# A change to a kernel

A Trainium2 kernel in raw Bass. Each change is traced through the code before it is run; then its result is given, and at the end why.

## The inputs

From the reference program:

~~~python
D_MODEL = 1024
BATCH = 1
SEQ = 512
DEPTH = 1
POOL_WINDOWS = (2, 4, 8, 16)
POOL_GROUPS = len(POOL_WINDOWS)
POOL_GROUP_W = 128
POOL_W = POOL_GROUPS * POOL_GROUP_W
N_HEADS = 8
HEAD_DIM = 64
N_KV_GROUPS = 2
HEADS_PER_GROUP = N_HEADS // N_KV_GROUPS
ATTN_W = N_HEADS * HEAD_DIM
KV_W = N_KV_GROUPS * HEAD_DIM
N_KV_SLOTS = 6
N_NSA_BRANCHES = 3
CMP_BLOCK = 32
CMP_STRIDE = 16
CMP_HIDDEN = 128
SEL_BLOCK = 64
N_SELECT = 16
WINDOW = 512
QUERY_CHUNK = 16
ROPE_THETA = 500000.0
ROT_DIM = HEAD_DIM // 4
N_MERGE = 2
D_FF = 2816
CONV_WIDTH = 3
IN_W = POOL_W + ATTN_W + N_KV_SLOTS * KV_W + N_HEADS * N_NSA_BRANCHES + N_MERGE * D_MODEL
RMS_EPS = 1e-6
NEG_INF = -1e30
SEL_FORCE = 1e9
DEPTH_2 = 2
CHUNK = 64
Q_BLOCK = 128
EPS = 1e-6
GLA_HEADS = 4
GLA_DK = 64
GLA_DV = 128
GLA_RANK = 16
GLA_TAU = 16.0
DSA_HEADS = 4
DSA_HD = 128
IDX_HEADS = 8
IDX_HD = 64
TOPK_MAX = 256
DIFF_HEADS = 4
DIFF_HD = 64
BR_W = 512
N_BRANCH = 3
N_IN = int(sum(SIZES))
F32 = jnp.float32
def setup_inputs(seed=0):
    out = dict(first_inputs(seed))
    for name, value in second_inputs(seed + 1).items():
        if name != "x":
            out[name + "_2"] = value
    return out
def setup_inputs(seed=0):
    import zlib
    import numpy as np
    out = dict(_drawn_inputs(seed))
    spreads = {}
    factors = {'q_norm_g': 8.0,
     'k_norm_g': 8.0,
     'conv_b': 8.0,
     'norm_g_2': 2.858,
     'gla_ba_2': 2.958,
     'gla_norm_g_2': 7.579,
     'dsa_qn_g_2': 8.0,
     'dsa_kn_g_2': 8.0,
     'diff_qn_g_2': 8.0,
     'diff_kn_g_2': 8.0,
     'diff_lq1_2': 3.294,
     'diff_lk1_2': 8.0,
     'diff_lk2_2': 8.0}
    for name, (base, spread) in spreads.items():
        noise = np.random.default_rng([zlib.crc32(name.encode()), seed]).standard_normal(out[name].shape)
        drawn = base * np.exp(spread * noise) if base else spread * noise
        out[name] = jnp.asarray(drawn.astype(out[name].dtype))
    for name, factor in factors.items():
        out[name] = (out[name] * factor).astype(out[name].dtype)
    return out
~~~

## The kernel

This version passes the check below. Parts that the changes do not touch are left out, as marked.

~~~python
from contextlib import ExitStack
import numpy as np
import concourse.bass as bass
from concourse import mybir
F32 = mybir.dt.float32
F32R = mybir.dt.float32r
BF16 = mybir.dt.bfloat16
I32 = mybir.dt.int32
ALU = mybir.AluOpType
ACT = mybir.ActivationFunctionType
AX = mybir.AxisListType
P = 128
S = 512
D = 1024
KT = D // P
QT = S // P
# ... lines 17 to 39 left out
V_QG, V_KG = 124, 125
# ... lines 41 to 45 left out
C_ID, C_ONE, C_SUF = 0, 128, 256
C_INVF, C_IND, C_CNT = 384, 392, 394
C_VALID, C_EPS, C_ONES1, C_S128, C_S64 = 458, 459, 460, 461, 462
C_LINIT, C_1ML = 463, 465
# ... lines 50 to 55 left out
PI_HI = float(np.float32(201 / 32))
PI_MID = float(np.float32(np.floor((TWO_PI - 201 / 32) * 2**20) / 2**20))
PI_LO = float(np.float32(TWO_PI - 201 / 32 - np.floor((TWO_PI - 201 / 32) * 2**20) / 2**20))
ROUND = float(1.5 * 2**23)
TAKEN = -3e38
# ... lines 61 to 69 stand in the diff
    for name, n, per in sections:
        at[name] = (c, n, t, per)
# ... lines 72 to 79 stand in the diff
POS2, CHUNKS2, TILES2 = positions(BLOCK2)
CHUNKS = CHUNKS1 + LAYERS * CHUNKS2
assert CHUNKS % 2 == 0
def section(name, l=None):
    if l is None:
        return POS1[name]
    c, n, t, per = POS2[name]
    return CHUNKS1 + CHUNKS2 * l + c, n, TILES1 + TILES2 * l + t, per
def two_block_kernel(nc, x_in, pos_in, w_in, vec_in, cst_in, msk_in, cmpw_in, small_in, out):
    with ExitStack() as ctx:
        def sb(name, shape, dt):
            return ctx.enter_context(nc.sbuf_tensor(name, shape, dt))
        def sem(name):
            return ctx.enter_context(nc.semaphore(name))
        xT = sb("xT", [P, KT, S], F32)
# ... lines 95 to 102 left out
        work = sb("work", [P, 15360], F32)
# ... lines 104 to 106 left out
        work_r = nc.alloc_sbuf_tensor_at("work_r", [P, 15360], F32R, offset=work_at)
        vec, cst, msk = sb("vec", [P, NVEC], F32), sb("cst", [P, NCST], F32), sb("msk", [P, NMSK], BF16)
# ... lines 109 to 114 stand in the diff
        po = [ctx.enter_context(nc.psum_tensor(f"po{i}", [P, S], F32)) for i in range(2)]
        def wv(at, *dims):
            n = int(np.prod(dims))
            v = work[:, at:at + n]
            if len(dims) == 2:
                v = v.rearrange("p (a b) -> p a b", a=dims[0])
            elif len(dims) == 3:
                v = v.rearrange("p (a b c) -> p a b c", a=dims[0], b=dims[1])
            return v
# ... lines 124 to 133 left out
        def con(c, n=1):
            return cst[:, c:c + n]
        ident, ones, suf = (con(c, P) for c in (C_ID, C_ONE, C_SUF))
# ... lines 137 to 139 left out
        mm_done, a_free = sem("mm_done"), sem("a_free")
        evac = sem("evac")
# ... lines 142 to 150 left out
        xg_hi, xg_lo = sem("xg_hi"), sem("xg_lo")
# ... lines 152 to 161 left out
        tr_done, pt_hi, pt_lo, pv_done = sem("tr_done"), sem("pt_hi"), sem("pt_lo"), sem("pv_done")
# ... lines 163 to 167 left out
        part_hi = sem("part_hi")
        ff_conv, ff_sig, ff_prod, ff_hi = sem("ff_conv"), sem("ff_sig"), sem("ff_prod"), sem("ff_hi")
# ... lines 170 to 176 stand in the diff
        lam_in, lam_sum, lam_exp = sem("lam_in"), sem("lam_sum"), sem("lam_exp")
        o_done, pool_out = sem("o_done"), sem("pool_out")
        wa2_hi, wa2_lo, alr_split = sem("wa2_hi"), sem("wa2_lo"), sem("alr_split")
        wa2_in, z_done, g_exp, g_la = sem("wa2_in"), sem("z_done"), sem("g_exp"), sem("g_la")
        la_split = sem("la_split")
        suf_done, decayed, kdec_ready = sem("suf_done"), sem("decayed"), sem("kdec_ready")
# ... lines 183 to 191 left out
        o_turned, o_sq, o_sum, o_gated = sem("o_turned"), sem("o_sq"), sem("o_sum"), sem("o_gated")
        go_out, y_scaled, gates_in = sem("go_out"), sem("y_scaled"), sem("gates_in")
# ... lines 194 to 214 left out
        def dve_conv(dve, c, slot):
            dve.wait_ge(w_hi, c + 1)
            nc.vector.tensor_tensor(wlo[:, slot, :], wraw[:, slot, :], whi[:, slot, :].bitcast(F32),
                                    ALU.subtract).then_inc(w_lo, 1)
# ... lines 219 to 223 left out
        def high_first(pe, c, out_ap, steps, moving, start, stop):
            for n, (w, act_, ready) in enumerate(steps):
                ready()
                for part in range(2):
                    pair = (act_[part], w[0]) if moving else (w[0], act_[part])
                    nc.tensor.matmul(out_ap, *pair, start=(start and n == 0 and part == 0), stop=False)
            pe.wait_ge(w_lo, c + 1)
            for n, (w, act_, _) in enumerate(steps):
                pair = (act_[0], w[1]) if moving else (w[1], act_[0])
                last = nc.tensor.matmul(out_ap, *pair, start=False, stop=(stop and n == len(steps) - 1))
            return last
        def weights(slot, kt, cols):
            return [w[:, slot, 0:kt * cols].rearrange("p (k n) -> p k n", k=kt) for w in (whi, wlo)]
# ... lines 237 to 240 left out
        def pe_fm(pe, name, l, h, kt, cols, ready=None, late=None, only=None, first=0, chunks=2):
            c0, n, t0, per = section(name, l)
            par0, slot0 = par_of(name, l)
            def body(j):
                for k in range(min(chunks, n)):
# ... lines 246 to 248 left out
                    wh, wl = weights(slot, kt, cols)
# ... lines 250 to 289 left out
        def pe_tm(pe, name, l, cols):
            c0, n, t0, per = section(name, l)
            par0, slot0 = par_of(name, l)
            for k in range(n):
                slot = (slot0 + k) % 2
                pe.wait_ge(w_lo, c0 + k + 1)
                wh, wl = weights(slot, KT, 256)
# ... lines 297 to 304 left out
        def pe_tile_part(pe, name, l, n, part, parts):
            c0, _, t0, per = section(name, l)
            par0, slot0 = par_of(name, l)
            k, m = n // per, n % per
            if part == 0:
                pe.wait_ge(w_hi, c0 + k + 1)
                pe.wait_ge(evac, t0 + n - 1)
            wh, wl = weights((slot0 + k) % 2, KT, 256)
            size = KT // parts
            cc = slice(m * P, m * P + P)
            last = high_first(pe, c0 + k, pp[(par0 + n) % 2][:, :], [
                ((wh[:, x, cc], wl[:, x, cc]), (hhi[:, x, :], hlo[:, x, :]), lambda: None)
                for x in range(part * size, part * size + size)], False, part == 0, part == parts - 1)
            if part == parts - 1:
                last.then_inc(mm_done, 1)
        def par_of(name, l):
            c, _, t, _ = section(name, l)
            return t % 2, c % 2
        def act_tiles(act, name, l, evacuate, only=None):
            c0, n, t0, per = section(name, l)
            par0, slot0 = par_of(name, l)
            def body(j):
                for k in range(min(2, n)):
                    for m in range(per):
                        t = t0 + (2 * j + k) * per + m
                        act.wait_ge(mm_done, t + 1)
                        evacuate(pp[(par0 + k * per + m) % 2], (2 * j + k) * per + m, m).then_inc(evac, 1)
                    act_next(act, name, l, c0 + 2 * j + k, (slot0 + k) % 2)
            if only is not None:
                body(only)
            else:
                pairs(act, max(1, n // 2), body, peel=is_last(name, l))
        def is_last(name, l):
            return name == "wout2" and l == LAYERS - 1
        def act_next(act, name, l, c, slot):
            if not is_last(name, l) or c + 2 < CHUNKS:
                act_conv(act, c + 2, slot)
        def dve_next(dve, name, l, after=None):
# ... lines 343 to 399 left out
        def pe_sums(pe, n):
            if n == 0:
                pe.wait_ge(sq_two, 1)
                pe.wait_ge(const_in, 16)
            else:
                pe.wait_ge(sq_acc, 7 * (n + 1))
            if n < 2:
                last = nc.tensor.matmul(ps[0][:, :], ones, squares(n, 0), start=True, stop=True)
            else:
                for i in range(QT):
                    last = nc.tensor.matmul(ps[0][:, i:i + 1], squares(n, 0)[:, P * i:P * i + P], ones[:, 0:1],
                                            start=(i == 0), stop=(i == QT - 1))
            last.then_inc(ss_done, 1)
        def pe_raw(pe, n, name, l, j, step, width=P):
            c0, _, t0, per = section(name, l)
# ... lines 415 to 420 left out
            wh, wl = weights((slot0 + k) % 2, KT, 256)
            cc = slice(m * P, m * P + width)
            if m == 0 and step == 0:
# ... lines 424 to 427 left out
                pe.wait_ge(xg_lo, KT * n + KT)
# ... lines 429 to 438 left out
            last.then_inc(mm_done, 1)
# ... lines 440 to 447 left out
        def act_root(act, n):
            act.wait_ge(ss_done, n + 1)
            if n < 2:
                nc.scalar.activation(squares(n, 0), ps[0][:, :], ACT.Abs_reciprocal_sqrt, bias=con(C_EPS)).then_inc(root_ready, 1)
                return
            nc.scalar.activation(stat[:, 40:44], ps[0][:, 0:QT], ACT.Sqrt, bias=con(C_EPS)).then_inc(root_ready, 1)
        def act_swap(act, n, k):
            if k < KT - 1:
                act.wait_ge(h_free, 7 * n + k + 1)
            else:
                act.wait_ge(mm_done, swap_tile(n) + 1)
# ... lines 459 to 469 left out
        def dve_inverse(dve, n):
# ... lines 471 to 481 left out
            make_diag(wv(norm_at(n, 3), QT, P), stat[:, 44:48]).then_inc(inv_ready, 1)
        def dve_normed(dve, n):
            if n >= 2:
                dve.wait_ge(inv_spread, n - 1)
            for k in range(KT):
                nc.vector.scalar_tensor_tensor(out=normed(n, k), in0=xT[:, k, :], scalar=gain(n, k), in1=ps[1][:, :],
                                               op0=ALU.mult, op1=ALU.mult).then_inc(t_ready, 1)
        def dve_swap(dve, n):
            for k in range(KT):
# ... lines 491 to 496 stand in the diff
        q_tm, tm_sq = xT[:, 0:4, :], [xT[:, 4 + b, :] for b in range(2)]
        v_f, g_f = wv(6144, 4, 256), wv(7168, 4, 24)
# ... lines 499 to 551 left out
        yr = [rv(0, 4, S), rv(2048, 4, S)]
# ... lines 553 to 562 left out
        iw_f, ik_f = wv(14592, 4, 8), wv(14624, S)
# ... lines 564 to 567 left out
        o_tm, osq_f = xT[:, 4:8, :], wv(14848, S)
        p2_f = [wv(14592, P), wv(13568, 256), wv(14080, 384), wv(13568, S)]
        gate_c = [xT[:, j, :] for j in range(4)] + [wv(4096 + 512 * j, S) for j in range(4)]
        a_f, z_a, br2_f, gsq_f = wv(4096, 4, S), wv(8192, 4, S), wv(12288, 2, S), wv(13312, S)
# ... lines 572 to 582 stand in the diff
            return wv(10240 + 512 * x, S) if x < 4 else wv(13312 + 512 * (x - 4), S)
        nmx = [stat[:, 4 * b:4 * b + 4] for b in range(2)]
        rsum = [stat[:, 8 + 4 * b:12 + 4 * b] for b in range(2)]
        rcp = [stat[:, 16 + 4 * b:20 + 4 * b] for b in range(2)]
# ... lines 587 to 797 left out
        def copy_to(dst, func=ACT.Copy, **kw):
            return lambda bank, n, m: nc.scalar.activation(tile(dst, n), bank[:, :], func, **kw)
# ... lines 800 to 822 left out
        def pe_branch(pe, name, l, operand, ready, chunks=None, tiles=range(4)):
            c0, n, t0, per = section(name, l)
            par0, slot0 = par_of(name, l)
            for k in chunks or range(n):
                pe.wait_ge(w_hi, c0 + k + 1)
                wh, wl = weights((slot0 + k) % 2, 4, 512)
# ... lines 829 to 841 left out
        def act_out(act, name, l, dst, norm):
            c0, _, t0, _ = section(name, l)
# ... lines 844 to 854 left out
        def dve_out(dve, name, l, src, norm):
            c0, _, t0, _ = section(name, l)
# ... lines 857 to 872 left out
        def dve_add_x(dve, src, n, t):
            dve.wait_ge(evac, t + 1)
            nc.vector.tensor_tensor(tile(xT, n), tile(xT, n), tile(src, n), ALU.add).then_inc(x_ready, 1)
        def y_rows(g):
            return slice(64 * g, 64 * g + 64)
# ... lines 878 to 881 left out
        def pe_tm_tile(pe, name, l, n, first=0, end=KT, ready=None):
            c0, _, t0, _ = section(name, l)
            par0, slot0 = par_of(name, l)
            k, i = n // QT, n % QT
            if i == 0:
                pe.wait_ge(w_lo, c0 + k + 1)
            pe.wait_ge(evac, t0 + n - 1)
            wh, wl = weights((slot0 + k) % 2, KT, 256)
            tt = slice(i * P, i * P + P)
            for x in range(first, end):
                if ready is not None:
                    ready(x)
                last = three(pp[(par0 + n) % 2][:, 0:256], (hhi[:, x, tt], hlo[:, x, tt]), (wh[:, x, :], wl[:, x, :]),
                             x == 0, x == KT - 1)
            if end == KT:
                last.then_inc(mm_done, 1)
        def act_tm_tile(act, name, l, n, dst, func=ACT.Copy, convert=True):
            c0, _, t0, _ = section(name, l)
            par0, slot0 = par_of(name, l)
            act.wait_ge(mm_done, t0 + n + 1)
            src = pp[(par0 + n) % 2][:, 0:256]
            if len(dst.shape) == 3:
                src = src.rearrange("p (h d) -> p h d", h=2)
            nc.scalar.activation(dst, src, func).then_inc(evac, 1)
            if n % QT == QT - 1 and convert:
                act_next(act, name, l, c0 + n // QT, (slot0 + n // QT) % 2)
        def wide_bank(name, l, i):
            par0, _ = par_of(name, l)
            return po[i] if name in FOUR_BANKS and i < 2 else pp[(par0 + i) % 2]
        def pe_wide(pe, name, l, p, first=0, end=4, ready=None):
            c0, _, t0, _ = section(name, l)
            _, slot0 = par_of(name, l)
            four = name in FOUR_BANKS
            i, half = (IN_FOUR if four else IN_TWO)[p]
            if first == 0:
                if i == 0:
# ... lines 918 to 926 stand in the diff
            if end == 4 and half == 1:
                last.then_inc(mm_done, 1)
            if end == 4 and half == 0 and i == QT - 1:
                last.then_inc(a_free, 1)
        def act_wide(act, name, l, i, dst, func=ACT.Copy):
            act.wait_ge(mm_done, section(name, l)[2] + i + 1)
            src = wide_bank(name, l, i)[:, :]
            if len(dst.shape) == 3:
                src = src.rearrange("p (h d) -> p h d", h=4)
            nc.scalar.activation(dst, src, func).then_inc(evac, 1)
        def act_after_first(act, name, l):
            act.wait_ge(a_free, 1 if l is None else 2 + len(WIDE) * l + WIDE.index(name))
            act_next(act, name, l, section(name, l)[0], par_of(name, l)[1])
        def act_after_second(act, name, l):
            act_next(act, name, l, section(name, l)[0] + 1, (par_of(name, l)[1] + 1) % 2)
# ... lines 942 to 954 left out
        def act_t(act, n, dst, bank, gain):
            act.wait_ge(t_done, n + 1)
            nc.scalar.activation(dst, bank[:, :], ACT.Copy, scale=gain).then_inc(t_hi, 1)
        def dve_t(dve, n, parts, bank, gain):
            dve.wait_ge(t_hi, n + 1)
            nc.vector.scalar_tensor_tensor(out=parts[1], in0=bank[:, :], scalar=gain, in1=parts[0].bitcast(F32),
                                           op0=ALU.mult, op1=ALU.subtract).then_inc(t_lo, 1)
# ... lines 962 to 1014 left out
        def act_relu(act, l, p):
            i, e = 1 + p // 4, 24 * l + 2 * p
            for g in range(2):
# ... lines 1018 to 1020 left out
                nc.scalar.activation(relu_f[(e + g) % 4][:, 0:P * (i + 1)], dot_bank(p, g)[:, 0:P * (i + 1)], ACT.Relu,
                                     scale=inv8[:, i:i + 1]).then_inc(ix_relu, 1)
# ... lines 1023 to 1111 left out
            return po[1] if s < 2 else po[0]
        T_LAYER = 24
# ... lines 1114 to 1134 stand in the diff
            for p in range(8):
                pe_wide(pe, "bv", l, p)
            pe_fm(pe, "bgate", l, h, KT, 256)
            for n in range(3):
                pe_tile_part(pe, "bz", l, n, 0, 1)
            tb, v0, u0 = T_LAYER * l, U1 + 8 * l, U1 + 12 * l
# ... lines 1141 to 1143 left out
            pe_tile_part(pe, "bz", l, 3, 0, 1)
            pe.wait_ge(ix_relu, 24 * l + 24)
            for s in range(4 + 1):
                if s < 4:
                    pe.wait_ge(t_lo, tb + 2 * s + 2)
                for i in range(QT):
# ... lines 1150 to 1166 left out
                    if s < 3 and i == 2:
                        if s > 0:
                            pe.wait_ge(t_lo, tb + 2 * s + 3)
# ... lines 1170 to 1178 left out
            tb, v0 = tb + 8, v0 + 4
# ... lines 1180 to 1184 left out
            for s in range(4 + 1):
                if s < 4:
                    pe.wait_ge(t_lo, tb + 2 * s + 2)
                for i in range(QT):
                    for kb in diff_values(s, 0) if i == 0 else ():
                        pe_pv_tm(pe, v0 + s - 2, s - 2, kb, po[s % 2])
                    if s < 4:
                        for row in diff_rows(s, i):
# ... lines 1193 to 1199 stand in the diff
                        if kb == 0 and s == 4:
                            pe.wait_ge(o_turned, 4 * l + 2)
                        pe_pv_tm(pe, v0 + s - 1, s - 1, kb, po[(s - 1) % 2])
# ... lines 1203 to 1208 left out
                    if s < 3 and i == 2:
                        if s > 0:
                            pe.wait_ge(t_lo, tb + 2 * s + 3)
                        pe_t(pe, key_bank(s), ck_tm[:, s + 1, :])
# ... lines 1213 to 1222 stand in the diff
            for i in range(QT):
# ... lines 1224 to 1237 stand in the diff
                for i in range(QT):
                    nc.tensor.matmul(po[0][:, 8 * hp + 2 * i:8 * hp + 2 * i + 2], la_f[:, i, hp * P:hp * P + P],
                                     con(C_IND, 2), start=True, stop=True)
# ... lines 1241 to 1245 left out
            pe_branch(pe, "cbr", l, lambda k: yr, lambda k, x: pe.wait_ge(t_lo, tb + 8 + x + 1))
            pe.wait_ge(kdec_ready, l + 1)
# ... lines 1248 to 1277 left out
            pe_branch(pe, "abr", l, lambda k: ya, lambda k, x: pe.wait_ge(t_lo, tb + 12 + x + 1))
            pe_fm(pe, "wout2", l, mr, KT, 256, lambda x: pe.wait_ge(m_lo, 4 + KT * l + x + 1),
                  late=(range(6), range(6, 8)))
            if l == LAYERS - 1:
# ... lines 1282 to 1303 stand in the diff
            nc.scalar.activation(ikr[0], ik_f, ACT.Copy).then_inc(part_hi, 1)
            query_high(2)
            for k in range(KT):
                act_swap(act, n0, k)
# ... lines 1308 to 1318 left out
            for x in range(4):
                nc.scalar.activation(xT[:, 4 + x, :], q_tm_l[:, x, :], ACT.Square).then_inc(ln_sq, 1)
# ... lines 1321 to 1324 left out
            for x in range(4):
                nc.scalar.activation(xT[:, x, :], k_tm_l[:, x, :], ACT.Square).then_inc(ln_sq, 1)
# ... lines 1327 to 1331 left out
            nc.scalar.activation(ln_root[:, 0:32], ln_ss[:, 0:32], ACT.Sqrt, scale=1.0 / P,
                                 bias=con(C_EPS)).then_inc(ln_rt, 1)
            act_tiles(act, "bgate", l, copy_to(merged, ACT.Sigmoid))
            tb, v0, u0 = T_LAYER * l, U1 + 8 * l, U1 + 12 * l
            c0, _, t0, _ = section("bz", l)
            par0, slot0 = par_of("bz", l)
            for n in range(4):
# ... lines 1339 to 1341 left out
                act.wait_ge(mm_done, t0 + n + 1)
                nc.scalar.activation(z_b[:, n, :], pp[(par0 + n) % 2][:, :], ACT.Silu).then_inc(evac, 1)
                if n % 2 == 1:
                    act_next(act, "bz", l, c0 + n // 2, (slot0 + n // 2) % 2)
            for s in range(4 + 1):
                for i in range(QT):
                    if s < 4:
                        if i == 0 and s >= 2:
                            act.wait_ge(tr_done, 4 * (v0 + s - 2) + 4)
                        act_exp(act, u0 + s, i, p_of(P_DSA, s % 2))
                    if s >= 1:
                        if i == 0:
                            act.wait_ge(pv_done, v0 + s - 2)
# ... lines 1355 to 1360 left out
                    t, half = IN_TWO[p]
# ... lines 1362 to 1370 left out
            act.wait_ge(pv_done, v0 + 3)
# ... lines 1372 to 1382 left out
            nc.scalar.activation(ln_root, ln_ss, ACT.Sqrt, scale=1.0 / 64, bias=con(C_EPS)).then_inc(ln_rt, 1)
            act_after_first(act, "cz", l)
            for i in range(2):
                act_wide(act, "cz", l, i, z_c[:, i, :], ACT.Silu)
            tb, v0 = tb + 8, v0 + 4
            act_t(act, tb, qr[0][0], ps[0], col(V_CQ + l))
# ... lines 1389 to 1394 stand in the diff
                for i in range(QT):
                    if s < 4:
                        if i == 0 and s >= 2:
                            act.wait_ge(tr_done, 4 * (v0 + s - 2) + 4)
# ... lines 1399 to 1406 left out
                    if s < 3 and i == 2:
                        act_t(act, tb + 2 * s + 3, kr[(s + 1) % 2][0], key_bank(s), col(V_CK + l))
                    if s < 4 and i % 2 == 1:
                        m = 2 * s + i // 2
                        act.wait_ge(mm_done, t0 + m + 1)
# ... lines 1412 to 1445 stand in the diff
            nc.scalar.activation(dec_f, po[0][:, 0:16].rearrange("p (a b) -> p a b", a=2), ACT.Exp,
                                 scale=1.0 / 16)
            act.drain().then_inc(decayed, 1)
            act_branch(act, "cbr", l, POST_BR(l, 1), br2_f)
            for c in range(8 + 1):
                t, half = IN_TWO[c] if c < 8 else (0, 0)
                if c == 1:
                    act.wait_ge(post, POST_BR(l, 2))
                    act.dma_start(xT[:, :, :], out).then_inc(x_back, 16)
# ... lines 1455 to 1468 left out
            nc.scalar.activation(ln_root[:, 0:16], ln_ss[:, 0:16], ACT.Sqrt, scale=1.0 / P,
                                 bias=con(C_EPS)).then_inc(ln_rt, 1)
            def gate(bank, n, m):
                return nc.scalar.activation(gate_a[n], bank[:, :], ACT.Sigmoid)
            act_tiles(act, "agate", l, gate, only=0)
            for x in range(4):
                act_t(act, tb + 12 + x, ya[0][:, x, :], D_BANKS[x], col(V_GLA + l))
            act_tiles(act, "agate", l, gate, only=1)
# ... lines 1477 to 1484 left out
            else:
                c0, _, t0, _ = section("wout2", l)
                par0, slot0 = par_of("wout2", l)
                for n in range(KT - 1):
                    act.wait_ge(mm_done, t0 + n + 1)
                    nc.scalar.activation(prod_f[:, n, :], pp[(par0 + n) % 2][:, :], ACT.Copy).then_inc(evac, 1)
# ... lines 1491 to 1494 left out
        def act_o(act, t):
            for g in range(2):
                act.wait_ge(o_done, 2 * t + g + 1)
                nc.scalar.activation(q_f[y_rows(g), t, :], po[g][y_rows(g), :], ACT.Copy).then_inc(o_out, 1)
        def act_y(act, n, x0, x1):
            for x in range(x0, x1):
                act.wait_ge(y_ready, 4 * n + x + 1)
                nc.scalar.activation(yr[0][:, x, :], z_b[:, x, :], ACT.Copy).then_inc(part_hi, 1)
# ... lines 1503 to 1511 left out
        def dve_branch(dve, name, l, b, also=None):
            c0, n, t0, per = section(name, l)
            _, slot0 = par_of(name, l)
            for k in range(n):
# ... lines 1516 to 1521 left out
                dve_conv(dve, c0 + k + 2, (slot0 + k) % 2)
        def dve_layer(dve, l):
# ... lines 1524 to 1556 stand in the diff
            dve_topk(dve, 1)
            dve_sums(dve, 16 * l + 4, 1, lambda x: xT[:, x, :], ln_ss[:, 16:32])
            dve.drain().then_inc(ln_sum, 1)
# ... lines 1560 to 1567 left out
            tb, v0, u0 = T_LAYER * l, U1 + 8 * l, U1 + 12 * l
# ... lines 1569 to 1612 left out
            tb, v0 = tb + 8, v0 + 4
            dve_t(dve, tb, qr[0], ps[0], col(V_CQ + l))
            dve_t(dve, tb + 1, kr[0], ps[1], col(V_CK + l))
            for s in range(4 + 1):
                for i in range(QT):
                    if s < 4:
# ... lines 1619 to 1626 left out
                        if s == 0 and i == 0:
                            for row in range(3):
                                dve_combine(dve, l, s, row)
                            cz = section("cz", l)[0] + 1
# ... lines 1631 to 1638 left out
                        dve_o_diff(dve, l, s - 2)
                    if 0 < s < 3 and i == 1:
# ... lines 1641 to 1669 stand in the diff
                nc.vector.tensor_scalar(a, pt[x][:, :], 0.0, None, ALU.min)
            dve.drain()
            nc.vector.tensor_tensor(la_f, la_f, za_f, ALU.subtract).then_inc(g_la, 1)
            nc.vector.tensor_copy(sufr, suf)
            dve.drain()
            la = la_f.rearrange("p a b -> p (a b)")
            nc.vector.tensor_scalar(la_r[0], la, 1.0 / 16, None, ALU.mult)
# ... lines 1677 to 1685 stand in the diff
            for c in range(8):
                dve.wait_ge(u_done, 8 * l + c // 4 * 4 + 4)
# ... lines 1688 to 1706 left out
            for i in range(QT):
                dve.wait_ge(o_gated, 8 * l + 4 + i + 1)
# ... lines 1709 to 1722 left out
            else:
                c0, _, t0, _ = section("wout2", l)
# ... lines 1725 to 1729 left out
                dve.wait_ge(mm_done, t0 + KT)
# ... lines 1731 to 1739 left out
        def dve_y_dsa(dve, l, s):
            dve.wait_ge(pv_done, U1 + 8 * l + s + 1)
            nc.vector.tensor_tensor(z_b[:, s, :], po[s % 2][:, :], z_b[:, s, :], ALU.mult).then_inc(y_ready, 1)
        def dve_o_diff(dve, l, s):
            dve.wait_ge(pv_done, U1 + 8 * l + 4 + s + 1)
            nc.vector.tensor_tensor(o_tm[:, s, :].rearrange("p (a d) -> p a d", a=QT),
                                    po[s % 2][:, :].rearrange("p (a d) -> p a d", a=QT),
                                    r1[s % 2].unsqueeze(2).broadcast_to([P, QT, P]), ALU.mult).then_inc(o_turned, 1)
# ... lines 1748 to 1751 left out
        def pool_layer(pool, l):
            p0 = PART1 + PART_LAYER * l
            v0 = U1 + 8 * l
# ... lines 1755 to 2698 left out
        def _(pool):
# ... lines 2700 to 2756 left out
        def _(sp):
            for what, a, b in FRONT[1:]:
# ... lines 2759 to 2761 left out
                else:
                    sp.dma_start(xT[:, a:b, :], x_in[:, a:b, :]).then_inc(x_in_sem[(0, 1, 2, 2, 3, 3, 4, 4)[a]], 16)
# ... lines 2764 to 2772 left out
            for k in range(3):
                sp.wait_ge(x_ready, 5 * KT + 2 * k + 2)
                sp.dma_start(out[:, 2 * k:2 * k + 2, :], xT[:, 2 * k:2 * k + 2, :]).then_inc(out_done, 16)
            sp.wait_ge(x_ready, 5 * KT + 7)
            sp.dma_start(out[:, 6, :], xT[:, 6, :]).then_inc(out_done, 16)
            sp.wait_ge(x_half, 4)
            sp.dma_start(out[:, 7, HALVES[0]], xT[:, 7, HALVES[0]]).then_inc(out_done, 16)
            sp.wait_ge(x_ready, 6 * KT)
            sp.dma_start(out[:, 7, HALVES[1]], xT[:, 7, HALVES[1]]).then_inc(out_done, 16)
# ... lines 2782 to 2785 left out
def _stream(a):
    chunks = []
    def put(m):
        t = _tiles(m)
        c = np.zeros((P, CHUNK), np.float32)
        c[:, :t.shape[1] * t.shape[2]] = t.reshape(P, -1)
        chunks.append(c)
    def columns(m, width=256):
        for c in range(0, m.shape[1], width):
            put(m[:, c:c + width])
    def rows(m):
        put(m[0:512])
        put(m[512:1024])
# ... lines 2799 to 2806 left out
    put(np.pad(np.tile(w[:, 1792:1816], 2), ((0, 0), (0, 208))))
    columns(w[:, 1816:3864])
    nsa_out = a["w_nsa_out"][0].reshape(2, 4, 64, D).transpose(1, 0, 2, 3).reshape(512, D)
    for m, half in ((a["w_pool_out"][0], 0), (a["w_pool_out"][0], 1), (nsa_out, 1), (nsa_out, 0)):
# ... lines 2811 to 2814 left out
    for n in ROUNDS:
        for f in range(first, first + n):
            put(np.concatenate([up[:, f * P:f * P + P], up[:, D_FF + f * P:D_FF + f * P + P]], axis=1))
        columns(down[first * P:(first + n) * P])
        first += n
# ... lines 2820 to 2827 stand in the diff
        rows(w[:, 2576:3088])
        columns(gate[:, 1024:2048])
        columns(w[:, 3672:4184])
        rows(w[:, 4184:4696])
        rows(w[:, 4696:5208])
        rows(w[:, 5208:5720])
# ... lines 2834 to 2840 stand in the diff
        rows(w[:, 1040:1552])
        columns(gate[:, 0:1024])
        columns(br[0], 512)
        columns(a["w_out_2"][l])
# ... lines 2845 to 2901 left out
def kernel(**inputs):
# ... lines 2903 to 2912 left out
    arrays = {
# ... lines 2914 to 2919 left out
        "cmp_w1": np.ascontiguousarray(w1.reshape(P, 32, P)),
        "small": np.ascontiguousarray(np.concatenate([
# ... lines 2922 to 2928 stand in the diff
    two_block_kernel(nc, *args)
    r = run_bass_kernel_spmd(nc, [arrays], core_ids=[0])
    y = r.results[0]["out_t"]
    return np.ascontiguousarray(y.transpose(1, 0, 2).reshape(D, S).T)[None]
~~~

## The check

Each version is built for the chip and then run in the instruction-level simulator with its race detector on. The run must end, and the outputs must be finite and agree with the reference within bounds. A version can fail by a data race, a semaphore race, a deadlock, NaN or inf, wrong values, a read of memory that it has not written, or a refusal by the build. The simulator fills memory that was never written with NaN and refuses most reads of bytes that still belong to an earlier tile.

## Change 1, to the kernel above

~~~diff
--- before.py
+++ after.py
@@ -61,9 +61,9 @@
 BLOCK1 = [("u", 2, 2), ("cmp", 1, 2), ("q", 2, 2), ("ksw", 1, 4), ("vsw", 1, 4), ("nsag", 1, 1),
           ("mg", 8, 2), ("merge1", 4, 4), ("wout", 4, 2),
           ("up0", 8, 2), ("down0", 4, 2), ("up1", 8, 2), ("down1", 4, 2), ("up2", 6, 2), ("down2", 4, 2)]
-BLOCK2 = [("ikg", 1, 1), ("iq", 2, 2), ("bq", 2, 2), ("bk", 2, 2), ("bv", 2, 2), ("bgate", 4, 2), ("bz", 2, 2),
+BLOCK2 = [("gki", 2, 2), ("iq", 2, 2), ("bq", 2, 2), ("bk", 2, 2), ("bv", 2, 2), ("bgate", 4, 2), ("bz", 2, 2),
           ("cq", 2, 2), ("ck", 2, 2), ("cv", 2, 2), ("bbr", 2, 4), ("cz", 2, 2), ("cgate", 4, 2),
-          ("gk", 1, 4), ("gv", 2, 2), ("gq", 1, 2), ("cbr", 2, 4), ("gz", 2, 2), ("agate", 4, 2), ("abr", 2, 4),
+          ("gv", 2, 2), ("gq", 1, 2), ("cbr", 2, 4), ("gz", 2, 2), ("agate", 4, 2), ("abr", 2, 4),
           ("wout2", 4, 2)]
 def positions(sections):
     at, c, t = {}, 0, 0
@@ -72,8 +72,10 @@
         c += n
         t += n * per
     return at, c, t
-WIDE = ("bq", "bk", "bv", "cq", "ck", "cv", "cz", "gv", "gz")
-FOUR_BANKS = ("q", "bq", "bk", "bv", "cz")
+WIDE = ("gki", "bq", "bk", "bv", "cq", "ck", "cv", "cz", "gv", "gz")
+KI = 344
+KI_IK, KI_ALR, KI_IW = 256, 320, 336
+FOUR_BANKS = ("q", "gki", "bq", "bk", "bv", "cz")
 IN_FOUR = [(i, half) for half in range(2) for i in range(QT)]
 IN_TWO = [(2 * pair + i, half) for pair in range(2) for half in range(2) for i in range(2)]
 POS1, CHUNKS1, TILES1 = positions(BLOCK1)
@@ -109,6 +111,8 @@
         stat = sb("stat", [P, 64], F32)
         nst = sb("nst", [P, 240], F32)
         alr_f = sb("alr_f", [P, S], F32)
+        gki = sb("gki", [P, QT, KI], F32)
+        wa2_f = sb("wa2_f", [P, 256], F32)
         pp = [ctx.enter_context(nc.psum_tensor(f"pp{i}", [P, S], F32)) for i in range(2)]
         ps = [ctx.enter_context(nc.psum_tensor(f"ps{i}", [P, S], F32)) for i in range(2)]
         pt = [ctx.enter_context(nc.psum_tensor(f"pt{i}", [P, S], F32)) for i in range(2)]
@@ -170,7 +174,7 @@
         ff_lo = sem("ff_lo")
         sum_made, sum_high, sum_low, a_split = sem("sum_made"), sem("sum_high"), sem("sum_low"), sem("a_split")
         seven_done, seven_kept, seven_read = sem("seven_done"), sem("seven_kept"), sem("seven_read")
-        iw_turned, iw_kept = sem("iw_turned"), sem("iw_kept")
+        ik_turned, ik_out = sem("ik_turned"), sem("ik_out")
         ix_parts, ix_done, ix_relu = sem("ix_parts"), sem("ix_done"), sem("ix_relu")
         x_ready = sem("x_ready")
         y_ready, y_lo, m_lo = sem("y_ready"), sem("y_lo"), sem("m_lo")
@@ -491,6 +495,8 @@
                 dve.wait_ge(nrm_hi, KT * n + k + 1)
                 nc.vector.tensor_tensor(hlo[:, k, :], normed(n, k), hhi[:, k, :].bitcast(F32),
                                         ALU.subtract).then_inc(nrm_lo, 1)
+        def x_raw(pe, n):
+            return lambda x: pe.wait_ge(xg_lo, KT * n + x + 1)
         def h_ready(pe, n):
             return lambda x: pe.wait_ge(nrm_lo, KT * n + x + 1)
         u_f, q_f, kcv_f, k_tm = wv(0, 4, S), wv(2048, 4, S), wv(4096, 2, S), wv(5120, 4, 256)
@@ -572,11 +578,11 @@
         gate_a = [wv(6144 + 512 * j, S) for j in range(4)] + [wv(10240 + 512 * j, S) for j in range(4)]
         ya = [rv(7168 + 2048 * y, 4, S) for y in range(2)]
         gq_f, kd_f, za_f, la_f = wv(6144, 2, S), wv(7168, 4, 256), wv(8192, 4, 256), wv(9216, 4, 256)
-        gv_f, gk_f = wv(10240, 4, S), wv(13824, 4, 256)
+        gv_f, gk_f = wv(10240, 4, S), gki[:, :, 0:256]
         alr_s, wa2_s = rv(9216, S), rv(9728, 256)
         st_f = [wv(12288 + 256 * b, 2, P) for b in range(4)]
         la_r, sufr = [rv(4096 + 1024 * y, 1024) for y in range(2)], rv(6144, P)
-        dec_f, wa2_f = wv(14848, 2, 8), wv(12288, 256)
+        dec_f = wv(14848, 2, 8)
         ln_ss, ln_root, ln_inv = nst[:, 0:64], nst[:, 104:168], nst[:, 168:232]
         r1 = [nst[:, 232 + 4 * b:236 + 4 * b] for b in range(2)]
         def sq_c(x):
@@ -918,9 +924,10 @@
                     pe.wait_ge(w_hi, c0 + half + 1)
                 if half == 0:
                     pe.wait_ge(evac, t0 + i - (3 if four else 1))
-            wh, wl = weights((slot0 + half) % 2, 4, 512)
+            width = KI if name == "gki" else 512
+            wh, wl = weights((slot0 + half) % 2, 4, width)
             tt = slice(i * P, i * P + P)
-            last = high_first(pe, c0 + half, wide_bank(name, l, i)[:, :], [
+            last = high_first(pe, c0 + half, wide_bank(name, l, i)[:, 0:width], [
                 ((wh[:, x, :], wl[:, x, :]), (hhi[:, 4 * half + x, tt], hlo[:, 4 * half + x, tt]),
                  lambda x=x: ready(4 * half + x) if ready is not None else None)
                 for x in range(first, end)], True, half == 0 and first == 0, half == 1 and end == 4)
@@ -1114,21 +1121,21 @@
         D_BANKS = (po[0], po[1], ps[0], ps[1])
         GLA_OUT = {4: (0, 1, 2, 3), 8: (4, 5, 6, 7)}
         def pe_layer(pe, l):
-            pe_raw(pe, 2 + l, "ikg", l, 0, 0, 112)
+            for p in range(8):
+                pe_wide(pe, "gki", l, p, ready=x_raw(pe, 2 + l) if p in (0, 4) else None)
+                if p == 5:
+                    pe_sums(pe, 2 + l)
             for j in range(4):
                 pe_raw(pe, 2 + l, "iq", l, j, j + 1)
+                if j == 0:
+                    pe.wait_ge(evac, section("gki", l)[2] + 4)
+                    for i in range(QT):
+                        last = nc.tensor.transpose(pt[0][0:KI_IW - KI_IK, i * P:i * P + P], gki[:, i, KI_IK:KI_IW], ident)
+                    last.then_inc(ik_turned, 1)
             for p in range(12):
                 pe_wide(pe, "bq" if p < 8 else "bk", l, p % 8, ready=h_ready(pe, 2 + l) if p in (0, 4) else None)
-                if p == 0:
-                    pe.wait_ge(evac, section("ikg", l)[2] + 1)
-                    for i in range(QT):
-                        last = nc.tensor.transpose(pt[0][:, 480 + 8 * i:488 + 8 * i], alr_f[64:72, i * P:i * P + P],
-                                                   ident[64:72, 64:72])
-                    last.then_inc(iw_turned, 1)
                 if p % 2 == 1:
                     pe_dots(pe, l, p - 1)
-                    if p == 1:
-                        pe.wait_ge(iw_kept, l + 1)
                     pe_dots(pe, l, p)
             for p in range(4, 8):
                 pe_wide(pe, "bk", l, p)
@@ -1193,7 +1200,7 @@
                             pe_score_diff(pe, l, s, row)
                         pe_tile_part(pe, "cgate", l, 2 * s + i // 2, 2 * (i % 2), 4)
                     else:
-                        pe_tm_tile(pe, "gk", l, i, 0, 4)
+                        pe_wide(pe, "gv", l, i, 0, 2)
                     for kb in diff_values(s, i) if s >= 1 and i > 0 else ():
                         if kb == 0 and s == 1:
                             pe.wait_ge(evac, section("cv", l)[2] + 4)
@@ -1213,10 +1220,8 @@
                     if s < 4:
                         pe_tile_part(pe, "cgate", l, 2 * s + i // 2, 2 * (i % 2) + 1, 4)
                     else:
-                        pe_tm_tile(pe, "gk", l, i, 4, 8)
+                        pe_wide(pe, "gv", l, i, 2, 4)
             pe_pv_tm(pe, v0 + 3, 3, 3, po[1])
-            for p in range(4):
-                pe_wide(pe, "gv", l, p)
             pe.wait_ge(wa2_lo, l + 1)
             pe.wait_ge(alr_split, l + 1)
             pe.wait_ge(pt_hi, 4 * (v0 + 4))
@@ -1224,14 +1229,13 @@
                 last = nc.tensor.matmul(pt[i // 2][:, 256 * (i % 2):256 * (i % 2) + 256], alr_s[0:96, i * P:i * P + P],
                                         wa2_s[0:96, :], start=True, stop=True)
             last.then_inc(z_done, 1)
-            for p in range(4, 6):
+            for p in range(4, 8):
                 pe_wide(pe, "gv", l, p)
+            pe_tile_part(pe, "gq", l, 0, 0, 1)
             for x in range(4):
                 pe.wait_ge(y_scaled, 8 * l + x + 1)
                 pe_t(pe, D_BANKS[x], o_tm[:, x, :])
-            for p in range(6, 8):
-                pe_wide(pe, "gv", l, p)
-            pe_fm(pe, "gq", l, h, KT, 256)
+            pe_tile_part(pe, "gq", l, 1, 0, 1)
             pe.wait_ge(g_la, l + 1)
             pe.wait_ge(t_lo, tb + 12)
             for hp in range(2):
@@ -1282,22 +1286,24 @@
                 stage_end(pe, "pe")
         def act_layer(act, l):
             n0 = 2 + l
-            c0, _, t0, _ = section("ikg", l)
-            par0, slot0 = par_of("ikg", l)
-            act.wait_ge(mm_done, t0 + 1)
-            for half in range(2):
-                nc.scalar.activation(ik_f[y_rows(half), :], pp[par0][0:64, :], ACT.Copy)
-            nc.scalar.activation(alr_f[64:72, :], pp[par0][64:72, :], ACT.Copy)
-            nc.scalar.activation(alr_f[0:16, :], pp[par0][96:112, :], ACT.Copy)
-            act.drain().then_inc(evac, 1)
-            act_root(act, n0)
-            act_next(act, "ikg", l, c0, slot0)
+            act_after_first(act, "gki", l)
+            for i in range(QT):
+                act.wait_ge(mm_done, section("gki", l)[2] + i + 1)
+                nc.scalar.activation(gki[:, i, :], wide_bank("gki", l, i)[:, 0:KI], ACT.Copy).then_inc(evac, 1)
+                if i == 1:
+                    act_root(act, n0)
+            act_after_second(act, "gki", l)
             c0, _, t0, _ = section("iq", l)
             par0, slot0 = par_of("iq", l)
             def query_high(n):
                 act.wait_ge(mm_done, t0 + n + 1)
                 nc.scalar.activation(iqr[0][:, n, :], pp[(par0 + n) % 2][:, :], ACT.Copy).then_inc(part_hi, 1)
             query_high(0)
+            act.wait_ge(ik_turned, l + 1)
+            for half in range(2):
+                nc.scalar.activation(ik_f[y_rows(half), :], pt[0][0:64, :], ACT.Copy)
+            nc.scalar.activation(alr_f[0:16, :], pt[0][64:80, :], ACT.Copy)
+            act.drain().then_inc(ik_out, 1)
             query_high(1)
             act_next(act, "iq", l, c0, slot0)
             act.wait_ge(ik_scaled, l + 1)
@@ -1389,6 +1395,7 @@
             act_t(act, tb + 1, kr[0][0], ps[1], col(V_CK + l))
             for i in range(2, 4):
                 act_wide(act, "cz", l, i, z_c[:, i, :], ACT.Silu)
+            act.dma_start(wa2_f[:, :], small_in[:, 6 * P + 256 * l:6 * P + 256 * l + 256]).then_inc(wa2_in, 16)
             c0, _, t0, _ = section("cgate", l)
             par0, slot0 = par_of("cgate", l)
             for s in range(4 + 1):
@@ -1412,34 +1419,40 @@
                         nc.scalar.activation(gate_c[m], pp[(par0 + m) % 2][:, :], ACT.Copy).then_inc(evac, 1)
                         if i == 3:
                             act_next(act, "cgate", l, c0 + s, (slot0 + s) % 2)
-                    if s == 4:
-                        act_tm_tile(act, "gk", l, i, gk_f[:, i, :])
+                    if s == 1 and i == 3:
+                        act.wait_ge(wa2_in, 16 * (l + 1))
+                        nc.scalar.activation(wa2_s[0:96, :], wa2_f[0:96, :], ACT.Copy).then_inc(wa2_hi, 1)
+                    if s == 4 and i >= 2:
+                        if i == 2:
+                            act.wait_ge(pv_done, v0 + 3)
+                        act_wide(act, "gv", l, i - 2, gv_f[:, i - 2, :])
             act.wait_ge(pv_done, v0 + 4)
-            act.dma_start(wa2_f, small_in[:, 6 * P + 256 * l:6 * P + 256 * l + 256]).then_inc(wa2_in, 16)
+            act.wait_ge(z_done, l + 1)
+            for x in range(2):
+                nc.scalar.activation(za_f[:, 2 * x:2 * x + 2, :].rearrange("p a b -> p (a b)"), pt[x][:, :], ACT.Abs)
             act.wait_ge(ln_sum, 4 * l + 3)
             nc.scalar.activation(ln_root[:, 0:16], ln_ss[:, 0:16], ACT.Sqrt, scale=1.0 / P,
                                  bias=con(C_EPS)).then_inc(ln_rt, 1)
-            act.wait_ge(wa2_in, 16 * (l + 1))
-            nc.scalar.activation(wa2_s[0:96, :], wa2_f[0:96, :], ACT.Copy).then_inc(wa2_hi, 1)
-            for i in range(2):
-                act_wide(act, "gv", l, i, gv_f[:, i, :])
-            nc.scalar.activation(xT[:, 0:4, :], xT[:, 0:4, :], ACT.Sigmoid)
-            act.wait_ge(z_done, l + 1)
-            for x in range(2):
-                nc.scalar.activation(za_f[:, 2 * x:2 * x + 2, :].rearrange("p a b -> p (a b)"), pt[x][:, :], ACT.Abs)
             act_after_first(act, "gv", l)
-            for x in range(4):
-                act_t(act, tb + 8 + x, yr[0][:, x, :], D_BANKS[x], con(C_1ML + l))
-            nc.scalar.activation(wv(4096, 4 * S), wv(4096, 4 * S), ACT.Sigmoid).then_inc(gates_in, 1)
-            for i in range(2, 4):
-                act_wide(act, "gv", l, i, gv_f[:, i, :])
-            act_after_second(act, "gv", l)
-            act.drain()
             za = za_f.rearrange("p a b -> p (a b)")
             nc.scalar.activation(za, za, ACT.Exp, scale=-1.0)
             act.drain()
             nc.scalar.activation(za, za, ACT.Ln, bias=con(C_ONES1)).then_inc(g_exp, 1)
-            act_tiles(act, "gq", l, copy_to(gq_f, scale=0.125))
+            for i in range(2, 4):
+                act_wide(act, "gv", l, i, gv_f[:, i, :])
+            act_after_second(act, "gv", l)
+            nc.scalar.activation(xT[:, 0:4, :], xT[:, 0:4, :], ACT.Sigmoid)
+            c0, _, t0, _ = section("gq", l)
+            par0, slot0 = par_of("gq", l)
+            act.wait_ge(o_gated, 8 * l + 4)
+            for n in range(2):
+                act.wait_ge(mm_done, t0 + n + 1)
+                nc.scalar.activation(gq_f[:, n, :], pp[(par0 + n) % 2][:, :], ACT.Copy, scale=0.125).then_inc(evac, 1)
+                if n == 0:
+                    for x in range(4):
+                        act_t(act, tb + 8 + x, yr[0][:, x, :], D_BANKS[x], con(C_1ML + l))
+            act_next(act, "gq", l, c0, slot0)
+            nc.scalar.activation(wv(4096, 4 * S), wv(4096, 4 * S), ACT.Sigmoid).then_inc(gates_in, 1)
             act.wait_ge(suf_done, l + 1)
             for x in range(2):
                 nc.scalar.activation(za_f[:, 2 * x:2 * x + 2, :].rearrange("p a b -> p (a b)"), pt[x][:, :], ACT.Exp)
@@ -1524,33 +1537,32 @@
             p0 = PART1 + PART_LAYER * l
             _, _, t0, _ = section("iq", l)
             par0, _ = par_of("iq", l)
-            c0 = section("ikg", l)[0]
+            c0 = section("gki", l)[0]
             def query_low(n, hi):
                 dve.wait_ge(part_hi, p0 + hi)
                 nc.vector.tensor_tensor(iqr[1][:, n, :], pp[(par0 + n) % 2][:, :], iqr[0][:, n, :].bitcast(F32),
                                         ALU.subtract).then_inc(evac, 1)
+            dve_conv(dve, c0 + 2, c0 % 2)
             dve_inverse(dve, 2 + l)
             nc.vector.tensor_scalar(inv8, stat[:, 44:48], 0.125, None, ALU.mult)
-            dve_conv(dve, c0 + 2, c0 % 2)
+            dve.wait_ge(evac, section("gki", l)[2] + 4)
+            nc.vector.scalar_tensor_tensor(out=iw_f, in0=gki[:, :, KI_IW:KI], scalar=float(8 ** -0.5), op0=ALU.mult,
+                                           op1=ALU.mult, in1=stat[:, 44:48].unsqueeze(2).broadcast_to([P, QT, 8]))
+            dve_conv(dve, c0 + 3, (c0 + 1) % 2)
             query_low(0, 1)
             dve.wait_ge(x_kept, 32 * (l + 1))
             dve_normed(dve, 2 + l)
+            dve.wait_ge(ik_out, l + 1)
             nc.vector.tensor_tensor(ik_f, ik_f, ps[1][:, :], ALU.mult).then_inc(ik_scaled, 1)
             nc.vector.tensor_tensor(alr_f[0:16, :], alr_f[0:16, :], ps[1][0:16, :], ALU.mult)
             query_low(1, 2)
-            dve_conv(dve, c0 + 3, (c0 + 1) % 2)
+            dve_conv(dve, c0 + 4, c0 % 2)
             dve.wait_ge(part_hi, p0 + 3)
             nc.vector.tensor_tensor(ikr[1], ik_f, ikr[0].bitcast(F32), ALU.subtract)
             query_low(2, 4)
             dve_swap(dve, 2 + l)
             query_low(3, 5)
             dve.drain().then_inc(ix_parts, 1)
-            dve.wait_ge(iw_turned, l + 1)
-            nc.vector.scalar_tensor_tensor(out=iw_f, in0=pt[0][:, 480:512].rearrange("p (i n) -> p i n", i=QT),
-                                           scalar=float(8 ** -0.5), op0=ALU.mult, op1=ALU.mult,
-                                           in1=stat[:, 44:48].unsqueeze(2).broadcast_to([P, QT, 8])
-                                           ).then_inc(iw_kept, 1)
-            dve.drain()
             for p in range(12):
                 dve_accumulate(dve, l, p)
             dve_sums(dve, 16 * l, 1, lambda x: xT[:, 4 + x, :], ln_ss[:, 0:16])
@@ -1641,29 +1653,26 @@
                         dve_t(dve, tb + 2 * s + 2, qr[(s + 1) % 2], po[s % 2], col(V_CQ + l))
                     if s < 3 and i == 2:
                         dve_t(dve, tb + 2 * s + 3, kr[(s + 1) % 2], key_bank(s), col(V_CK + l))
+                    if s == 2 and i == 3:
+                        dve.wait_ge(wa2_hi, l + 1)
+                        nc.vector.tensor_tensor(wa2_s[64:96, :], wa2_f[64:96, :], wa2_s[64:96, :].bitcast(F32),
+                                                ALU.subtract).then_inc(wa2_lo, 1)
                     if s >= 2 and i == 3:
                         dve_o_sum(dve, l, s - 2)
-                    if s >= 1 and i == 2:
+                    if 1 <= s <= 3 and i == 2 or s == 4 and i == 0:
                         dve_conv(dve, section("cgate", l)[0] + s + 1, (section("cgate", l)[0] + s + 1) % 2)
+            c0, slot0 = section("gv", l)[0], par_of("gv", l)[1]
             dve_o_diff(dve, l, 3)
-            dve_conv(dve, section("gk", l)[0] + 2, section("gk", l)[0] % 2)
             dve_o_sum(dve, l, 3)
             dve.drain().then_inc(ln_sum, 1)
             dve.wait_ge(ln_rt, 4 * l + 3)
             inverse_root(dve, ln_inv[:, 0:16], ln_root[:, 0:16], ln_ss[:, 0:16], P)
-            dve.wait_ge(wa2_hi, l + 1)
-            nc.vector.tensor_tensor(wa2_s[64:96, :], wa2_f[64:96, :], wa2_s[64:96, :].bitcast(F32),
-                                    ALU.subtract).then_inc(wa2_lo, 1)
             for x in range(4):
                 dve.wait_ge(o_gated, 8 * l + x + 1)
                 piece = o_tm[:, x, :].rearrange("p (a d) -> p a d", a=QT)
                 nc.vector.tensor_tensor(piece, piece, ln_inv[:, 4 * x:4 * x + 4].unsqueeze(2).broadcast_to([P, QT, P]),
                                         ALU.mult).then_inc(y_scaled, 1)
-            c0, slot0 = section("gv", l)[0], par_of("gv", l)[1]
             dve_conv(dve, c0 + 2, slot0)
-            for x in range(4):
-                dve_t(dve, tb + 8 + x, [y[:, x, :] for y in yr], D_BANKS[x], con(C_1ML + l))
-            dve_conv(dve, c0 + 3, (slot0 + 1) % 2)
             dve.wait_ge(g_exp, l + 1)
             for x in range(2):
                 a = la_f[:, 2 * x:2 * x + 2, :].rearrange("p a b -> p (a b)")
@@ -1677,9 +1686,15 @@
             dve.drain()
             nc.vector.scalar_tensor_tensor(out=la_r[1], in0=la, scalar=1.0 / 16, in1=la_r[0].bitcast(F32), op0=ALU.mult,
                                            op1=ALU.subtract).then_inc(la_split, 1)
+            dve_conv(dve, c0 + 3, (slot0 + 1) % 2)
+            for x in range(4):
+                dve_t(dve, tb + 8 + x, [y[:, x, :] for y in yr], D_BANKS[x], con(C_1ML + l))
             dve_next(dve, "gq", l)
             dve.wait_ge(decayed, l + 1)
-            nc.vector.tensor_tensor(kd_f, gk_f, za_f, ALU.mult).then_inc(kdec_ready, 1)
+            for i in range(QT):
+                last = nc.vector.scalar_tensor_tensor(out=kd_f[:, i, :], in0=gk_f[:, i, :], scalar=stat[:, 44 + i:45 + i],
+                                                      in1=za_f[:, i, :], op0=ALU.mult, op1=ALU.mult)
+            last.then_inc(kdec_ready, 1)
             dve.wait_ge(gates_in, l + 1)
             dve_branch(dve, "cbr", l, 1)
             c0, slot0 = section("gz", l)[0], par_of("gz", l)[1]
@@ -2820,8 +2835,7 @@
     for l in range(LAYERS):
         w, br = a["w_in_2"][l], a["w_br_2"][l]
         gate = w[:, 6232:]
-        put(np.concatenate([w[:, 3600:3672], np.zeros((D, 24), np.float32), w[:, 1024:1040],
-                            np.zeros((D, 144), np.float32)], axis=1))
+        rows(np.concatenate([w[:, 256:512], w[:, 3600:3664], w[:, 1024:1040], w[:, 3664:3672]], axis=1))
         columns(w[:, 3088:3600])
         rows(w[:, 1552:2064])
         rows(w[:, 2064:2576])
@@ -2834,7 +2848,6 @@
         columns(br[1], 512)
         rows(w[:, 5720:6232])
         columns(gate[:, 2048:3072])
-        columns(w[:, 256:512])
         rows(w[:, 512:1024])
         columns(w[:, 0:256])
         columns(br[2], 512)
@@ -2922,7 +2935,7 @@
             a["pool_w"][0].transpose(1, 0, 2).reshape(P, 4 * P), np.concatenate([w2, w2], axis=2).reshape(P, 2 * P),
             wa2.reshape(P, LAYERS * 256)], axis=1)),
     }
-    nc = bacc.Bacc("TRN2", target_bir_lowering=False, num_devices=1)
+    nc = bacc.Bacc("TRN2", target_bir_lowering=False, num_devices=1, dynamic_dma_scratch_size=4096)
     args = [nc.dram_tensor(name, v.shape, mybir.dt.from_np(v.dtype), kind="ExternalInput").ap()
             for name, v in arrays.items()]
     args.append(nc.dram_tensor("out_t", (P, KT, S), F32, kind="ExternalOutput").ap())
~~~

### Trace

1. The diff in order.
   - BLOCK2: `gki` (2 chunks, 4 tiles) replaces `ikg` (1, 1) and `gk` (1, 4). WIDE and FOUR_BANKS gain `gki`; KI is 344.
   - New SBUF tensors `gki` and `wa2_f`. `iw_turned`/`iw_kept` become `ik_turned`/`ik_out`. `x_raw` is added, `gk_f` and `wa2_f` move, and `pe_wide` takes a width.
   - PE: `gki` first with `pe_sums` at p 5, a transpose into pt[0], `gv` split in quarters during s=4, and `gq` tiles around the y transposes.
   - ACT: new `gki` evacuation, earlier wa2 load, gv 0 and 1 inside s=4, and a reordered Abs/Exp/Ln part.
   - DVE: early `iw_f`, moved converts, early wa2 low part, `dve_t` later, `kd_f` scaled.
   - Host: column packing, DMA scratch 4096.

2. Counts. Chunks per layer: -1 -1 +2 = 0, so CHUNKS keeps its parity. Tiles per layer: -1 -4 +4 = -1, and every wait takes its base from `section`. `a_free` target is 2 + 10l + index: gki gives 2 after q's 1, and gv has index 8, giving 10 in layer 0. WIDE is in section order and each wide section increments once. These agree.

3. Space. `gki` adds 4*344*4 = 5504 bytes and `wa2_f` 1024, together 6528 bytes per partition. The scratch argument becomes 4096 bytes. The Trainium skill (SBUF page) puts the descriptor reserve at 16 KiB, so 12288 bytes come back. No new shortage shows.

4. Is the packing right? The columns are 256 gk, 64 ik, 16 alr, 8 iw, at 0, 256, 320, 336. A piece holds 4*344 = 1376 values per partition, and `weights(..., 4, 344)` reads that layout. The output is 344 fp32 = 1376 bytes, inside a bank. The transpose takes columns 256:336 and gives 80 partitions; rows 0:64 are ik and 64:80 alr, as ACT reads them.

5. Can pt[0] be overwritten early? PE waits evac t0+4 and transposes; ACT waits `ik_turned`, copies, then `act.drain().then_inc(ik_out, 1)`. DVE waits `ik_out` before `ik_scaled`, and `ix_parts` follows. The wait inside `pe_dots` is left out; if it is on `ix_parts`, the bank is protected.

6. Start of the layer on DVE. `dve_conv(c0+2)` needs w_hi c0+3, given by `act_after_first` once p=3 is issued and done. `dve_inverse` needs the root, from `pe_sums` at p=5. Then evac t0+4, then `dve_conv(c0+3)`, which follows `act_after_second`. PE iq tile 0 needs w_lo c0+3, already given. No cycle. `iw_f` is written early; the old drain before `dve_accumulate` is gone, but `dve.drain().then_inc(ix_parts, 1)` now stands between write and read.

7. Quarter-wise gv. IN_TWO: p=0 (0,0), p=1 (1,0), p=2 (0,1), p=3 (1,1). At i=2 PE needs gv chunk 1, which is cgate c0+5. DVE converts c0+2, +3, +4 at s=1..3, and c0+5 at s=4, i=0. ACT supplies c0+5 high at s=3, i=3. ACT reads gv 0 at i=2 and gv 1 at i=3, where PE completes them. Start flag is set only at half 0, first 0. It closes.

8. wa2. The DMA targets a dedicated buffer; ACT waits 16(l+1), writes `wa2_s`, and DVE subtracts at s=2 after `wa2_hi`. Whether rv 9728..9983 is idle at s=1 depends on layout lines left out. `wa2_f` layer 1 load comes long after layer 0's `wa2_lo` reads on DVE.

9. gq. PE: gv 4..7, gq 0 (evac t0-1), y transposes, gq 1 (evac t0). ACT: gv 2, gv 3, then o_gated, gq 0, four `act_t`, gq 1. DVE: y_scaled, convert of gq's weights, g_exp, g_la, convert of the next, `dve_t`, `dve_next`. ACT's g_exp needs z_done, ln_sum and a_free, all reachable. No hang.

10. kd. Raw gk for token tile i is multiplied by `stat[:, 44+i]`, one inverse per token partition, and by za_f. The scale matches the normalisation left out of the raw product. The last of four increments `kdec_ready` on an in-order queue.

11. Abs, Exp, Ln on ACT. Old order: Abs into za_f, other work, `act.drain()`, Exp. The diff has `-            act.drain()` directly above the kept `za = ...`. New order: Abs x=0, Abs x=1 (neither has an increment), wait ln_sum, Sqrt to `ln_root` with ln_rt, `act_after_first`, then `activation(za, za, ACT.Exp, scale=-1.0)`. Is the read of wv 8192..9215 ordered after the Abs writes?

12. Candidate closers. ln_sum comes from DVE's o_sum, which does not depend on the Abs. a_free comes from gv p=5 on PE, which needs evac of gv 0 and 1, done before the Abs. ln_rt is incremented after the Abs, but ACT waits on nothing derived from it before Exp. The weight convert inside `act_next` is left out, but the only thing it plausibly waits on is weights. No printed wait or drain orders Abs before Exp.

13. Does queue order suffice? The Trainium skill (VectorE page) warns that program order alone does not protect a same-engine read after write, and reports a ScalarE accumulator output read stale as the next op's scale. It also says one intervening op removed the effect on DVE, so values may come right here; that is timing, not an order. The code drains between Exp and Ln on the same bytes.

14. Weighing. Numerics, counts, waits and packing close. The unseen layout for wa2_s and gv_f remains open. The strongest fault is the missing drain between Abs and Exp on za_f, present on every schedule, which a race detector would report as unordered accesses before any wrong number appears. The forecast is a data race.

Verdict before the run: it fails with a data race (chance of passing: 36 in 100).

### Result

The version failed with a data race.

~~~text
RaceCondition: Single-core race (core 0)
READ(work) without proper synchronization with prior op WRITE(work) which is Activation instruction #805, but this READ is only synchronized with Activation instructions through #804.
Prior Instruction I-12341 : ACT Activation wait:S[z_done]>=1 out=[dt.float32@work_set+8192:[[15360, 128], [1, 512]]] in=[dt.float32@pt0_set:[[512, 128], [1, 512]], 0, 1, 0] func=ActivationFunctionType.Abs 
Current Instruction I-12348 : ACT Activation out=[dt.float32@work_set+8192:[[15360, 128], [1, 1024]]] in=[dt.float32@work_set+8192:[[15360, 128], [1, 1024]], 0, -1, 0] func=ActivationFunctionType.Exp 
~~~

## Trying a fix

Steps 11 and 12 already name this fault. Activation #805, I-12341, is the first Abs, waiting `z_done` and writing work from 8192; I-12348 is the Exp reading 1024 values there, synchronized only through #804. Restoring the removed `act.drain()` before Exp supplies the missing order.

~~~diff
--- before.py
+++ after.py
@@ -1436,4 +1436,5 @@
             act_after_first(act, "gv", l)
             za = za_f.rearrange("p a b -> p (a b)")
+            act.drain()
             nc.scalar.activation(za, za, ACT.Exp, scale=-1.0)
             act.drain()
~~~

The drain stands after both Abs writes and before the Exp that reads them, so both halves of `za_f` are complete. It also orders the gate copies before the two later Sigmoids. It waits only for work already issued on ACT, so no new cycle or count arises. The remaining risk is a second fault hidden by the first: the early `wa2_s` write or the later `dve_t` calls may meet another user of their bytes in lines left out. Chance of passing: 80 in 100.

The patched version passed the check.

The run confirms that one `act.drain()` before the Exp removes the reported race, and the check found no second fault; the patched version was not run on a chip. The patch cures the fault. It gives up any overlap of the Exp with earlier ACT work, including the Sqrt into `ln_root`, which the Exp does not read. The forecast's worry about `wa2_s` and `dve_t` was a guess at left-out lines.

## Why change 1 failed

The deciding rule, from the message, is that a same-engine read after write needs a completion order, not queue order. Before the change, the `act.drain()` directly above `za = ...` gave that order; a drain waits until the engine is idle.

On a chip the harm is unclear. The Trainium skill's VectorE page reports a stale ScalarE accumulator read, and that one intervening op removed the effect on DVE.

The trace in hindsight. Steps 11 and 12 decided it, and both hold: the deleted `act.drain()` was seen, then `ln_sum`, `ln_rt` and `a_free` were tested as closers and rejected. Step 12 guessed about the left-out convert in `act_next`; the message settles that nothing there orders the Abs.

Steps 5 and 8 left the wait in `pe_dots` and the `wa2_s` layout open. Since the patched version passed with only the drain added, the check has no objection to these, nor to the packing, counts or space.

To carry over. To carry over, when instructions of one engine other than TensorE are moved, or a drain among them is cut, list each pair of accesses to the same bytes, at least one of them a write, that the drain stood between, and check that some completion wait or drain still separates them; waits on other engines' unrelated work do not.
